# A change to a kernel

A Trainium2 kernel in raw Bass for eight cores. Each change is traced through the code before it is run; then its result is given, and at the end why.

## The inputs

From the reference program:

~~~python
D_MODEL = 1024
BATCH = 4
SEQ = 8192
DEPTH = 1
N_MEM = 256
EPS = 1e-6
MIX_WIDTH = D_MODEL
ATTN_WIDTH = MIX_WIDTH // 2
ATTN_HEAD_DIM = 64
ATTN_Q_HEADS = ATTN_WIDTH // ATTN_HEAD_DIM
ATTN_KV_HEADS = ATTN_Q_HEADS // 4
ATTN_KV_WIDTH = ATTN_KV_HEADS * ATTN_HEAD_DIM
WINDOW = 128
BLOCK = 128
HGRN_WIDTH = MIX_WIDTH - ATTN_WIDTH
HGRN_VAL_DIM = 128
HGRN_HEADS = HGRN_WIDTH // HGRN_VAL_DIM
HGRN_KEY_DIM = 128
HGRN_FDIM = HGRN_HEADS * HGRN_KEY_DIM
CHUNK = 64
IN_SPLITS = (ATTN_WIDTH, ATTN_KV_WIDTH, ATTN_KV_WIDTH, HGRN_FDIM, HGRN_FDIM, HGRN_WIDTH, HGRN_WIDTH)
IN_PROJ_WIDTH = sum(IN_SPLITS)
CA_HEADS = 4
CA_HEAD_DIM = D_MODEL // CA_HEADS
CA_WIDTH = CA_HEADS * CA_HEAD_DIM
D_FF = 2816
CONV_WIDTH = 3
def setup_inputs(seed: int = 0) -> dict:
    key = jax.random.key(seed)
    ks = jax.random.split(key, 24)
    f32 = jnp.float32
    def w(k, shape, fan_in):
        return jax.random.normal(k, shape, f32) * (fan_in ** -0.5)
    def gain(k, shape):
        return 1.0 + 0.01 * jax.random.normal(k, shape, f32)
    return {
        "x": jax.random.normal(ks[0], (BATCH, SEQ, D_MODEL), f32),
        "mem": jax.random.normal(ks[1], (BATCH, N_MEM, D_MODEL), f32),
        "mix_pre_norm": gain(ks[2], (DEPTH, D_MODEL)),
        "w_in": w(ks[3], (DEPTH, D_MODEL, IN_PROJ_WIDTH), D_MODEL),
        "attn_sinks": 0.5 * jax.random.normal(ks[4], (DEPTH, ATTN_Q_HEADS), f32),
        "hgrn_lb_logits": 0.1 * jax.random.normal(ks[5], (DEPTH + 1, HGRN_FDIM), f32),
        "hgrn_out_norm": gain(ks[6], (DEPTH, HGRN_VAL_DIM)),
        "w_out": w(ks[7], (DEPTH, MIX_WIDTH, D_MODEL), MIX_WIDTH),
        "mix_post_norm": gain(ks[8], (DEPTH, D_MODEL)),
        "ca_pre_norm": gain(ks[9], (DEPTH, D_MODEL)),
        "mem_norm": gain(ks[10], (DEPTH, D_MODEL)),
        "ca_wq": w(ks[11], (DEPTH, D_MODEL, CA_WIDTH), D_MODEL),
        "ca_wk": w(ks[12], (DEPTH, D_MODEL, CA_WIDTH), D_MODEL),
        "ca_wv": w(ks[13], (DEPTH, D_MODEL, CA_WIDTH), D_MODEL),
        "ca_wo": w(ks[14], (DEPTH, CA_WIDTH, D_MODEL), CA_WIDTH),
        "ca_post_norm": gain(ks[15], (DEPTH, D_MODEL)),
        "ffn_pre_norm": gain(ks[16], (DEPTH, D_MODEL)),
        "ffn_w_up": w(ks[17], (DEPTH, D_MODEL, 2 * D_FF), D_MODEL),
        "ffn_conv_w": w(ks[18], (DEPTH, CONV_WIDTH, 2 * D_FF), CONV_WIDTH),
        "ffn_conv_b": 0.01 * jax.random.normal(ks[19], (DEPTH, 2 * D_FF), f32),
        "ffn_w_down": w(ks[20], (DEPTH, D_FF, D_MODEL), D_FF),
        "ffn_post_norm": gain(ks[21], (DEPTH, D_MODEL)),
    }
~~~

## The kernel

This version passes the check below. Parts that the changes do not touch are left out, as marked.

~~~python
import numpy as np
from collections import deque
from contextlib import ExitStack
import concourse.bass as bass
import concourse.mybir as mybir
from concourse.bass_utils import run_bass_kernel_spmd
F32 = mybir.dt.float32
BF16 = mybir.dt.bfloat16
AF = mybir.ActivationFunctionType
ALU = mybir.AluOpType
AX = mybir.AxisListType
D = 1024
# ... lines 13 to 18 left out
RING = 8
NCB = 5
NPRE = 31
SIZES = [3, 4, 4, 4, 4, 4, 4, 4]
XBUF = 8
def slot_table():
    names = [f"ck{c}" for c in range(8)] + [f"cv{c}" for c in range(8)]
    names += [f"wq{c}" for c in range(8)] + [f"co{c}" for c in range(8)]
    names += [f"f{h}" for h in range(4)] + [f"i{s}" for s in range(4)] + ["k", "v"]
    names += [f"qh{h}" for h in range(4)] + [f"gh{h}" for h in range(4)] + [f"q{c}" for c in range(4)]
    names += [f"wo{n}{s}" for n in range(2) for s in range(4)]
    names += [f"up{c}" for c in range(2 * NPAIR)]
    names += [f"dn{n}_{s}" for n in range(2) for s in range(11)]
    return {n: i for i, n in enumerate(names)}
# ... lines 33 to 39 stand in the diff
    sub = W[rows][:, n * 512:(n + 1) * 512]
    return sub.reshape(2, 128, 512).transpose(1, 0, 2).reshape(128, 1024)
def build_wslots(inp):
    w_in = np.asarray(inp["w_in"][0], np.float32)
    ws = np.zeros((NSLOT, 128, 1024), np.float32)
    ar = np.arange(128)
    a64 = np.arange(64)
    for c in range(4):
        ws[SLOTS[f"q{c}"]] = _stationary(w_in, np.concatenate([c * 64 + a64, (c + 4) * 64 + a64]))
    ws[SLOTS["k"]] = _stationary(w_in, 512 + ar)
    ws[SLOTS["v"]] = _stationary(w_in, 640 + ar)
    for h in range(4):
        ws[SLOTS[f"qh{h}"]] = _stationary(w_in, 768 + h * 128 + ar)
        ws[SLOTS[f"f{h}"]] = _stationary(w_in, 1280 + h * 128 + ar)
        ws[SLOTS[f"gh{h}"]] = _stationary(w_in, 2304 + h * 128 + ar)
    for s in range(4):
        ws[SLOTS[f"i{s}"]] = _moving(w_in[:, 1792:2304], slice(s * 256, s * 256 + 256), 0)
    w_out = np.asarray(inp["w_out"][0], np.float32)
    rows = np.concatenate([np.concatenate([c * 64 + a64, (c + 4) * 64 + a64]) for c in range(4)] + [512 + np.arange(512)])
    dn = np.asarray(inp["ffn_w_down"][0], np.float32)
    for n in range(2):
        for s in range(4):
            ws[SLOTS[f"wo{n}{s}"]] = _moving(w_out, rows[s * 256:s * 256 + 256], n)
        for s in range(11):
            ws[SLOTS[f"dn{n}_{s}"]] = _moving(dn, slice(s * 256, s * 256 + 256), n)
    cq = np.asarray(inp["ca_wq"][0], np.float32)
    ck = np.asarray(inp["ca_wk"][0], np.float32)
    cv = np.asarray(inp["ca_wv"][0], np.float32)
    co = np.asarray(inp["ca_wo"][0], np.float32)
    for c in range(8):
        ws[SLOTS[f"ck{c}"]] = _stationary(ck, c * 128 + ar)
        ws[SLOTS[f"cv{c}"]] = _stationary(cv, c * 128 + ar)
        ws[SLOTS[f"wq{c}"]] = cq[:, c * 128:(c + 1) * 128].T
        ws[SLOTS[f"co{c}"]] = co[c * 128:(c + 1) * 128]
    up = np.asarray(inp["ffn_w_up"][0], np.float32)
    for c in range(2 * NPAIR):
        ws[SLOTS[f"up{c}"]] = _stationary(up, c * 128 + ar)
    return ws
# ... lines 78 to 114 left out
class Signal:
    def __init__(self, nc, es, name):
        self.sem = es.enter_context(nc.semaphore(name))
        self.n = 0
        self.at = {}
    def up(self, key, by=1):
        self.n += by
        self.at[key] = self.n
        return by
    def due(self, key):
        return self.sem, self.at[key]
class Waits:
# ... lines 127 to 129 left out
    def wait_ge(self, sig, key):
        v = sig.at[key]
        if self.seen.get(id(sig), 0) < v:
            self.seen[id(sig)] = v
            self.e.wait_ge(sig.sem, v)
    def due(self, sig, key):
        self.seen[id(sig)] = max(self.seen.get(id(sig), 0), sig.at[key])
        return sig.due(key)
class Banks:
# ... lines 139 to 144 left out
    def take(self, key, sig, done):
        bank, free = self.free.popleft()
        self.free.append((bank, (sig, done)))
# ... lines 148 to 152 left out
    def then_inc(self, sem, by=1):
        return self
# ... lines 155 to 164 left out
def weave(a, b, lead=1.0):
    ta, tb = sum(c for c, _ in a) or 1, sum(c for c, _ in b) or 1
    out, i, j, pa, pb = [], 0, 0, 0.0, 0.0
    while i < len(a) or j < len(b):
        if j >= len(b) or (i < len(a) and pa / ta <= lead * pb / tb):
            pa += a[i][0]
            out.append(a[i])
            i += 1
        else:
            pb += b[j][0]
            out.append(b[j])
            j += 1
    return out
def front(g, nblk):
# ... lines 179 to 189 left out
    s += [(0, ("PRa", g, 0)), (0, ("PRa", g, 1)), (40 * n, ("IV", g)), (0, ("PRb", g, 0))]
    s += [(8 * n, ("Q", g, c)) for c in range(4)] + [(8 * n, ("K", g)), (0, ("PRb", g, 1))]
    S1, H1, S2, H2, H3, H4 = (lambda b, m=m, c=c: (c, (m, g, b)) for m, c in (
        ("S1", 8), ("H1", 4), ("S2", 9), ("H2", 2), ("H3", 4), ("H4", 1)))
    N2, T2, C2, N3, T3 = (lambda b, m=m, c=c: (c, (m, g, b)) for m, c in (
        ("N2", 0), ("T2", 4), ("C2", 4), ("N3", 0), ("T3", 4)))
    W, C1, C3 = (lambda p, m=m: (16 * min(2, nblk), (m, g, p)) for m in ("W", "C1", "C3"))
    roll = (0, ("ROLL", g))
    if nblk == 1:
        s += [S1(0), H1(0), S2(0), H2(0), roll, H3(0), H4(0), W(0), N2(0), T2(0), C1(0), C2(0), C3(0), N3(0), T3(0)]
        return s
    s += [S1(0), H1(0), S2(0), H2(0), S1(1), H1(1), H3(0), H4(0), S2(1), H2(1), S1(2), H1(2), H3(1), H4(1),
          S2(2), H2(2), W(0), S1(3), H1(3), H3(2), H4(2), N2(0), N2(1), S2(3), H2(3), roll, T2(0), T2(1), H3(3), H4(3),
          C1(0), W(1), C2(0), C2(1), N2(2), N2(3), C3(0), T2(2), T2(3), C1(1), N3(0), C2(2), N3(1), C2(3),
          T3(0), T3(1), C3(1), N3(2), N3(3), T3(2), T3(3)]
    return s
# ... lines 206 to 212 stand in the diff
            s += [(0, ("XL", g + 1, b)) for b in range(NB)]
    for n in range(2):
# ... lines 215 to 221 stand in the diff
        if p:
# ... lines 223 to 228 stand in the diff
            for i in range(m):
                pre.append((4, ("PT", p + 1, i)))
                if i == 0 and m > 3:
                    pre.append((0, ("PN", p + 1, 3)))
    for i in range(SIZES[-1]):
        pre += [(2, ("PK", len(SIZES) - 1, i)), (2, ("PU", len(SIZES) - 1, i))]
    pre.append((0, ("YI",)))
    ca = [(0, ("MN", 0)), (0, ("MN", 1)), (4, ("MT", 0)), (4, ("MT", 1))]
# ... lines 237 to 243 stand in the diff
    for g in range(nmain):
        f = ffn(g, g + 1 >= nmain)
        if g + 1 < nmain:
            k = f.index((16, ("U", g, 4)))
            steps += [(0, ("COR", g))] + f[:k] + weave(front(g + 1, NB), f[k:], 1.08)
        else:
            steps += [(0, ("COR", g))] + f
    return [s for _, s in steps]
def build_program(TH):
    nmain = TH // 512
    nc = bass.Bass("TRN2", target_bir_lowering=False)
    xp = nc.dram_tensor("xp", [NPRE, 128, D], F32, kind="ExternalInput").ap()
    xm = nc.dram_tensor("xm", [1 + 4 * nmain, 128, D], F32, kind="ExternalInput").ap()
    mem = nc.dram_tensor("mem", [2, 128, D], F32, kind="ExternalInput").ap()
    ws = nc.dram_tensor("wslots", [NSLOT, 128, 1024], F32, kind="ExternalInput").ap()
    vecs_d = nc.dram_tensor("vecs", [128, NVEC], F32, kind="ExternalInput").ap()
    gains_d = nc.dram_tensor("gains", [6, 128, D], F32, kind="ExternalInput").ap()
# ... lines 261 to 263 left out
    wb = nc.dram_tensor("wb", [NSLOT + 16, 128, 1024], BF16, kind="Internal").ap()
    es = ExitStack()
    def sb(shape, dt, name):
        return es.enter_context(nc.sbuf_tensor("t_" + name, list(shape), dt))
    X = [sb([128, D], F32, f"X{i}") for i in range(XBUF)]
# ... lines 269 to 290 left out
    ring = [sb([128, 1024], BF16, f"ring{i}") for i in range(RING)]
# ... lines 292 to 318 left out
    MIXPRE, FFNPRE, MIXPOST, CAPOST, FFNPOST = gain
# ... lines 320 to 325 left out
    pw = aT[:].rearrange("p j n -> p (j n)")[:, 0:10240].rearrange("p (s n) -> p s n", n=1024)
    PW = {"f": 0, "i": 4, "k": 8, "v": 9}
    KmT = qT[:].rearrange("p a n -> p (a n)").rearrange("p (c m) -> p c m", m=256)
    kp = [kt, qs]
    vt = [vtok, gs]
    front_banks = Banks([es.enter_context(nc.psum_tensor(f"fbank{i}", [128, 512], F32)) for i in range(3)])
    ffn_all = [es.enter_context(nc.psum_tensor(f"ubank{i}", [128, 512], F32)) for i in range(4)]
    ffn_banks = Banks(ffn_all[:3])
    UB = ffn_all[3]
    tbank = Banks([es.enter_context(nc.psum_tensor("tbank", [128, 1024], BF16))])
    anybank = ffn_all[0]
    tany = tbank.first[0]
# ... lines 338 to 360 stand in the diff
    def xid(g, b):
        return NPRE + (0 if g < 0 else 1 + 4 * g + b)
    def pid(p, b):
        return sum(SIZES[:p]) + b
    def pair(g, p):
        return [0] if g < 0 else [2 * p, 2 * p + 1]
    def numbered():
        n = 0
        for s in steps:
            keys = {"PN": 1, "MN": 1, "N1": 1, "N2": 1, "N3": 1}.get(s[0], 0)
            if keys:
                order[s] = n
                n += 1
            elif s[0] == "C1":
# ... lines 375 to 380 left out
    TURN = {"PN": "PT", "MN": "MT", "N1": "T1", "N2": "T2", "N3": "T3", "P": "C2"}
# ... lines 382 to 387 left out
    for s in steps:
        if s[0] == "U":
            npairs[s[1], s[2]] = len(npairs)
    pair_of = {i: s for s, i in npairs.items()}
    gelu_of = {}
    for g in range(nmain):
        done = 0
        for s in steps:
            if s[0] == "G" and s[1] == g:
                for j in range(done, s[2] + 1):
                    gelu_of[g, j] = s[2]
                done = s[2] + 1
# ... lines 400 to 405 stand in the diff
        def weights(name):
# ... lines 407 to 418 stand in the diff
                if i == 0 and free:
                    m._wait_ge(*free)
            m.then_inc(mm.sem, mm.up(key))
        def turn(key, src, n, ready, sig, done):
            t, free = tbank.take(key, sig, done)
            W.wait_ge(*ready)
            for k in range(n):
                m = e.transpose(t[:, k * 128:(k + 1) * 128], src(k), ident[:])
                if k == 0 and free:
                    m._wait_ge(*free)
            m.then_inc(mm.sem, mm.up(key))
# ... lines 430 to 437 left out
        def pn(*a):
            pass
        def pt(p, b):
            turn_tile(("PT", p, b), ("PN", p, b))
        def pkv():
            W.wait_ge(dve, ("PT", 0, 0))
            b, free = front_banks.take(("PK0",), act, ("PK0",))
            W.wait_ge(pwin, "pw")
            group(b[:, 0:128], [(pw[:, PW["k"], k * 128:(k + 1) * 128], hT[:, k, 0:128]) for k in range(8)], ("PK0",), free)
            b, free = front_banks.take(("PV0",), dve, ("PV0",))
# ... lines 448 to 457 stand in the diff
        def pk(p, b):
            turn(("PK", p, b), lambda h: kp[p % 2][:, h, b * 128:(b + 1) * 128], 4, (dve, ("kp", p, 3)), act, ("PK", p, b))
        def pu(p, b):
            W.wait_ge(act, ("PK", p, b))
            W.wait_ge(act, ("PI", p, b))
            for h in range(4):
                m = e.matmul(UB[:, h * 128:(h + 1) * 128], ktok[b % 2][:, h * 128:(h + 1) * 128],
                             vt[p % 2][:, b, h * 128:(h + 1) * 128], start=p == 0 and b == 0 and h == 0,
                             stop=p == len(SIZES) - 1 and b == SIZES[p] - 1 and h == 3, skip_group_check=True)
            m.then_inc(mm.sem, mm.up(("PU", p, b)))
# ... lines 468 to 471 left out
        def ck(c, m="CK", name="ck"):
# ... lines 473 to 477 left out
        def cv(c):
            ck(c, "CV", "cv")
        def af(h):
            ww = [weights(f"wq{2 * h + d}") for d in range(2)]
# ... lines 482 to 511 left out
        def iv(g):
# ... lines 513 to 521 left out
            used(*[j for _, j in ii], jv)
# ... lines 523 to 526 left out
        def s1(g, b):
# ... lines 528 to 530 left out
            for i, mk in enumerate((mp, mask[0])):
                pb = []
                for v in range(2):
                    o, free = front_banks.take(("S1", g, b, i, v), act, ("S1", g, b, i, v))
                    pb.append(o)
# ... lines 536 to 574 left out
        def h2(g, b):
            W.wait_ge(act, ("H1", g, b))
            W.wait_ge(act, (g, "i", b))
            o, free = front_banks.take(("U", g, b), dve, ("Y", g, b))
# ... lines 579 to 583 left out
            m.then_inc(mm.sem, mm.up(("U", g, b)))
# ... lines 585 to 615 left out
        def w(g, p):
# ... lines 617 to 619 left out
            rows(g, "W", p, lambda n, s: f"wo{n}{s}",
# ... lines 621 to 623 left out
        def c1(g, p):
            W.wait_ge(dve, ("T2", g, pair(g, p)[-1]))
            rows(g, "C1", p, lambda n, s: f"A{n}{s}", lambda b, c: hTc[b % 2][:, c, :], act)
        def c2(g, b):
            turn_tile(("C2", g, b), ("P", g, b))
        def c3(g, p):
            W.wait_ge(dve, ("C2", g, pair(g, p)[-1]))
            rows(g, "C3", p, lambda n, s: f"B{n}{s}", lambda b, c: hTc[b % 2][:, c, :], dve)
        def t3(g, b):
            turn_tile(("T3", g, b), ("N3", g, b))
        def uh_(j):
            ww = [weights(f"up{c}") for c in (j, NPAIR + j)]
            W.wait_ge(dve, ("T3", -1, 0))
            o, free = ffn_banks.take(("UH", j), act, ("UH", j))
            for i, (w_, _) in enumerate(ww):
# ... lines 639 to 645 left out
        def u(g, j):
            W.wait_ge(dve, ("T3", g, NB - 1))
            for c in (j, NPAIR + j):
                w_, jw = weights(f"up{c}")
                o, free = ffn_banks.take(("U", g, "ffn", c), dve, ("tap2", g, c))
                group(o[:], [(w_[:, k_ * 128:(k_ + 1) * 128], hTf[:, k_, :]) for k_ in range(8)], ("U", g, "ffn", c), free)
                used(jw)
        def d(g, n, s):
            if s == 0:
                at["d"] = [ffn_banks.take(("D", g, n, b), dve, ("DE", g, n, b)) for b in range(NB)]
            w_, j = weights(f"dn{n}_{s}")
            for i in range(2):
                W.wait_ge(pool, ("aT", g, 2 * s + i))
                for b, (o, free) in enumerate(at["d"]):
# ... lines 660 to 668 left out
        W.wait_ge(masks_in, "masks")
        W.wait_ge(dve, "ones")
        W.wait_ge(act, "esink")
        does = {"PT": pt, "PKV": pkv, "PF": pf, "PI": pi, "PK": pk, "PU": pu, "YI": yi, "MT": mt, "CK": ck, "CV": cv,
                "AF": af, "BF": bf, "T1": t1_, "F": f, "QH": qh, "GH": gh, "IV": iv, "Q": q, "K": k, "S1": s1, "S2": s2,
                "H1": h1, "H2": h2, "H3": h3, "H4": h4, "W": w, "T2": t2, "C1": c1, "C2": c2, "C3": c3, "T3": t3,
                "UH": uh_, "U": u, "D": d}
        for i, s in enumerate(steps):
            at["step"] = i
            if s[0] in does:
                does[s[0]](*s[1:])
    def scalar(e):
        W = Waits(e)
# ... lines 682 to 692 left out
        def square(bank, key, accum):
# ... lines 694 to 696 left out
            squares.append(("ss", *key))
# ... lines 698 to 701 left out
        def fb(key):
            return front_banks.of.get(key, anybank)
        def ub(key):
            return ffn_banks.of.get(key, anybank)
        def pn(p, b):
            i = pid(p, b)
            W.wait_ge(xin[i % XBUF], i)
            norm(("PN", p, b), X[i % XBUF][:])
        def pkv():
            from_bank(kT[:, 0:128], fb(("PK0",))[:, 0:128], AF.Copy, ("PK0",), ("PK0",))
        def pf(p, h):
            N = SIZES[p] * 128
# ... lines 714 to 716 left out
        def pi(p, b):
            if p > 1 and b < SIZES[p - 2]:
                W.wait_ge(mm, ("PU", p - 2, b))
            from_bank(vt[p % 2][:, b, :], fb(("PI", p, b))[:], AF.Copy, ("PI", p, b), ("PI", p, b))
        def pk(p, b):
# ... lines 722 to 724 left out
            elif p:
                W.wait_ge(mm, ("PU", p - 1, SIZES[p - 1] - 1))
            from_bank(ktok[b % 2][:], tany[:, 0:512], AF.Copy, ("PK", p, b), ("PK", p, b))
        def mn(i):
            W.wait_ge(memin, "mem")
            norm(("MN", i), tpost[:, i, :])
        def ck(c):
# ... lines 732 to 741 left out
        def bf(h):
            for n in range(2):
                for mh in range(2):
                    W.wait_ge(folded, "A1")
                    from_bank(stage[:, 4 * n + h, mh * 512:(mh + 1) * 512], ub(("BF", h, n, mh))[:], AF.Copy,
                              ("BF", h, n, mh), ("BF", h, n, mh))
        def n1(g, b):
            i = xid(g, b)
            W.wait_ge(xin[i % XBUF], i)
            norm(("N1", g, b), X[i % XBUF][:])
        def f(g, h):
            if g < 0:
                W.wait_ge(dve, ("kp", len(SIZES) - 1, 3))
# ... lines 755 to 758 left out
        def qh(g, h):
            N = nblk(g) * 128
            if g < 0:
                W.wait_ge(mm, ("PK", len(SIZES) - 1, SIZES[-1] - 1))
# ... lines 763 to 765 left out
        def gh(g, h):
            N = nblk(g) * 128
            if g < 0:
                W.wait_ge(mm, ("PU", len(SIZES) - 1, SIZES[-1] - 1))
# ... lines 770 to 778 left out
        def iv(g):
            for b in range(nblk(g)):
                if g < 0:
                    W.wait_ge(mm, ("PU", len(SIZES) - 1, SIZES[-1] - 1))
# ... lines 783 to 785 left out
        def prb(g, hp):
# ... lines 787 to 789 left out
            if g >= 0:
                W.wait_ge(dve, ("X", g - 1, "C3", nblk(g - 1) - 1))
# ... lines 792 to 801 left out
        def k(g):
            N = nblk(g) * 128
            if g >= 0:
                W.wait_ge(pool, ("ROLL", g - 1))
# ... lines 806 to 821 left out
        def h1(g, b):
            if b > 1:
                W.wait_ge(mm, ("U", g, b - 2))
# ... lines 825 to 842 left out
        def post(g, tag, p):
            o = 8 if tag == "C3" else 0
# ... lines 845 to 856 left out
        def n2(g, b):
            W.wait_ge(dve, ("X", g, "W", b))
            norm(("N2", g, b), X[xid(g, b) % XBUF][:])
        def c1(g, p):
            if p or g >= 0:
                W.wait_ge(dve, ("P", g, pair(g, p - 1)[-1]) if p else ("P", g - 1, nblk(g - 1) - 1))
            for n in range(2):
                for b in pair(g, p):
                    for i in range(2):
                        hh = 2 * n + i
                        e.activation(out=P[:, b % 2, hh * 256:(hh + 1) * 256], in_=fb(("C1", g, b, n))[:, i * 256:(i + 1) * 256],
                                     func=AF.Exp, scale=1.0 / 16.0, bias=nmx[:, b % 2, hh:hh + 1],
                                     accum_out=den[:, b % 2, hh:hh + 1])._wait_ge(*W.due(dve, ("nmx", g, b, n))).then_inc(
                                         act.sem, act.up(("C1", g, b, n)))
        def c3(g, p):
            post(g, "C3", p)
        def n3(g, b):
            W.wait_ge(dve, ("X", g, "C3", b))
            norm(("N3", g, b), X[xid(g, b) % XBUF][:])
        def uh_(j):
# ... lines 877 to 883 stand in the diff
            if i >= NCB:
                W.wait_ge(pool, ("aT", *pair_of[i - NCB]))
            if j == 0:
                W.wait_ge(pool, ("COR", g))
            for a, c in enumerate((j, NPAIR + j)):
                key = ("U", g, "ffn", c)
                from_bank(cbuf[:, i % NCB, a, :], ub(key)[:], AF.Identity, key, ("c0", g, c),
                          bias=vecs[:, V_CB + c:V_CB + c + 1], scale=vecs[:, V_CW + 88 + c:V_CW + 88 + c + 1])
                from_bank(uh[:, c, :], ub(key)[:, 510:512], AF.Copy, key, ("u", g, c))
        def gelu(g, k_):
            for j in batch[g, k_]:
                c = cbuf[:, npairs[g, j] % NCB, 0, :]
                e.activation(out=c, in_=c, func=AF.Gelu_apprx_tanh)._wait_ge(*W.due(pool, ("cor", g, j))).then_inc(
                    act.sem, act.up(("gelu", g, j)))
        def de(g, n):
            for b in range(NB):
                square(ub(("D", g, n, b))[:], ("D", g, n, b), fs[:, n, b:b + 1])
        def fp(g):
            e.activation(out=fs[:, 3, :], in_=fs[:, 2, :], func=AF.Ln, bias=EPS, scale=1.0 / D)._wait_ge(
                *W.due(dve, ("sum", "D", g))).then_inc(act.sem, act.up(("ln", "D", g)))
            e.activation(out=fs[:, 4, :], in_=fs[:, 3, :], func=AF.Exp, scale=-0.5)._wait_ge(
                *W.due(act, ("ln", "D", g))).then_inc(act.sem, act.up(("rs", "D", g)))
        W.wait_ge(cin, "rest")
        e.activation(out=esink[:], in_=cbuf[0:2, 0, 0, :], func=AF.Exp).then_inc(act.sem, act.up("esink"))
        e.activation(out=lbt, in_=lbt, func=AF.Exp)._wait_ge(*W.due(dve, "lbt")).then_inc(act.sem, act.up("lb1"))
        e.activation(out=lbt, in_=lbt, func=AF.Ln, bias=1.0, scale=1.0)._wait_ge(*W.due(act, "lb1")).then_inc(
            act.sem, act.up("lb2"))
        e.activation(out=lbt, in_=lbt, func=AF.Exp, scale=-1.0)._wait_ge(*W.due(act, "lb2")).then_inc(act.sem, act.up("lb3"))
# ... lines 912 to 918 stand in the diff
    def vector(e):
        W = Waits(e)
        def fb(key):
            return front_banks.of.get(key, anybank)
        def ub(key):
            return ffn_banks.of.get(key, anybank)
        def from_bank(o, bank, key, done):
            e.tensor_copy(o, bank)._wait_ge(*W.due(mm, key)).then_inc(dve.sem, dve.up(done))
        def norm(key, x, gain_):
            c = order[key] % 32
            t = hr[order[key] % 3]
            before = tile_before(key)
            if before:
                W.wait_ge(mm, before)
            if gain_ is None:
                e.tensor_scalar(t[:], x, st[:, 2, c:c + 1], None, ALU.mult)._wait_ge(*W.due(act, key)).then_inc(
                    dve.sem, dve.up(key))
            else:
                e.scalar_tensor_tensor(t[:], x, st[:, 2, c:c + 1], gain_[:], ALU.mult, ALU.mult)._wait_ge(
                    *W.due(act, key)).then_inc(dve.sem, dve.up(key))
# ... lines 939 to 944 stand in the diff
                W.wait_ge(mm, ("PI", p - 1, SIZES[p - 1] - 1))
            turned_to(hT[:, :, b * 128:(b + 1) * 128], ("PT", p, b))
        def pkv():
            from_bank(Vw[:, 0, :], fb(("PV0",))[:, 0:128], ("PV0",), ("PV0",))
        def pf(p, h):
            N = SIZES[p] * 128
            if p == 0:
                e.memset(bb[:, h, 0:1], 1.0).then_inc(dve.sem, dve.up(("W0", p, h)))
            else:
                M = SIZES[p - 1] * 128
                e.tensor_copy(bb[:, h, 0:1], bb[:, h, M:M + 1])._wait_ge(*W.due(dve, ("kp", p - 1, h))).then_inc(
# ... lines 956 to 961 left out
            if p > 1:
                W.wait_ge(mm, ("PK", p - 2, SIZES[p - 2] - 1))
            e.scalar_tensor_tensor(kp[p % 2][:, h, :N], th[:, h, :N], -1.0, bb[:, h, 0:N], ALU.add, ALU.mult)._wait_ge(
                *W.due(dve, ("scan", p, h))).then_inc(dve.sem, dve.up(("kp", p, h)))
        def yi():
            W.wait_ge(mm, ("PU", len(SIZES) - 1, SIZES[-1] - 1))
            e.tensor_copy(Y[:], UB[:].rearrange("p (h v) -> p h v", v=128)).then_inc(dve.sem, dve.up(("YI",)))
        def mn(i):
            W.wait_ge(memgain, "mem")
# ... lines 971 to 973 left out
        def n1(g, b):
            norm(("N1", g, b), X[xid(g, b) % XBUF][:], MIXPRE)
        def t1_(g, b):
            if g < 0:
                W.wait_ge(mm, ("PI", len(SIZES) - 1, SIZES[-1] - 1))
# ... lines 979 to 996 left out
        def iv(g):
            for b in range(nblk(g)):
                if g >= 0:
                    W.wait_ge(pool, ("ROLL", g - 1))
                from_bank(Vw[:, b + 1, :], fb((g, "v", b))[:, 0:128], (g, "v", b), (g, "v", b))
        def prb(g, hp):
# ... lines 1003 to 1036 left out
        def h2(g, b):
# ... lines 1038 to 1048 left out
            e.tensor_tensor(Y[:], fb(("U", g, b))[:].rearrange("p (h v) -> p h v", v=128), z3, ALU.add)._wait_ge(
                *W.due(mm, ("U", g, b))).then_inc(dve.sem, dve.up(("Y", g, b)))
# ... lines 1051 to 1057 left out
        def post(g, tag, p, gain_):
            o = 8 if tag == "C3" else 0
# ... lines 1060 to 1069 left out
            for b in pair(g, p):
                x = X[xid(g, b) % XBUF]
# ... lines 1072 to 1076 left out
        def n2(g, b):
            norm(("N2", g, b), X[xid(g, b) % XBUF][:], None)
        def t2(g, b):
            if g >= 0 and b < 2:
                W.wait_ge(mm, ("C3", g - 1, nblk(g - 1) - 1, 1))
            elif b > 1:
                W.wait_ge(mm, ("C3", g, b - 2, 1))
            turned_to(hTc[b % 2][:], ("T2", g, b))
        def c1(g, p):
            for n in range(2):
                for b in pair(g, p):
                    key = ("C1", g, b, n)
# ... lines 1089 to 1093 left out
            for b in pair(g, p):
# ... lines 1095 to 1099 left out
                e.reciprocal(rd[:, b % 2, :], den[:, b % 2, :])._wait_ge(*W.due(act, ("C1", g, b, 1))).then_inc(
# ... lines 1101 to 1104 left out
        def c2(g, b):
            W.wait_ge(mm, ("C1", g, b, 1))
            turned_to(hTc[b % 2][:], ("C2", g, b))
        def c3(g, p):
            post(g, "C3", p, CAPOST)
        def n3(g, b):
            norm(("N3", g, b), X[xid(g, b) % XBUF][:], FFNPRE)
        def t3_(g, b):
            if g < 0:
                W.wait_ge(mm, ("BF", 3, 1, 1))
            elif g == 0:
                W.wait_ge(mm, ("UH", NPAIR - 1))
# ... lines 1117 to 1123 stand in the diff
                cc = cbuf[:, i % NCB, a, :]
                e.scalar_tensor_tensor(cc[:, 1:512], o[:, 0:511], vecs[:, V_CW + 44 + c:V_CW + 44 + c + 1], cc[:, 1:512],
                                       ALU.mult, ALU.add)._wait_ge(*W.due(act, ("u", g, c))).then_inc(
                                           dve.sem, dve.up(("tap1", g, c)))
                e.scalar_tensor_tensor(cc[:, 2:512], o[:, 0:510], vecs[:, V_CW + c:V_CW + c + 1], cc[:, 2:512],
                                       ALU.mult, ALU.add)._wait_ge(*W.due(dve, ("tap1", g, c))).then_inc(
                                           dve.sem, dve.up(("tap2", g, c)))
        def de(g, n):
            h = slice(n * 512, (n + 1) * 512)
            W.wait_ge(pool, ("aT", g, NPAIR - 1))
            for b in range(NB):
                e.tensor_tensor(tD[:, b, n, :], ub(("D", g, n, b))[:], FFNPOST[:, h], ALU.mult)._wait_ge(
                    *W.due(act, ("ss", "D", g, n, b))).then_inc(dve.sem, dve.up(("DE", g, n, b)))
        def fp(g):
            e.tensor_tensor(fs[:, 2, :], fs[:, 0, :], fs[:, 1, :], ALU.add).then_inc(dve.sem, dve.up(("sum", "D", g)))
            W.wait_ge(dve, ("DE", g, 1, NB - 1))
            for b in range(NB):
                x = X[xid(g, b) % XBUF]
# ... lines 1142 to 1145 left out
        e.memset(rmask[:], 1.0).then_inc(dve.sem, dve.up("ones"))
        e.memset(rmask[:].rearrange("p (c t) -> p c t", t=128)[:, :, 0:1], 0.0)._wait_ge(*W.due(dve, "ones")).then_inc(
            dve.sem, dve.up("ones"))
        e.memset(dK[:, :, 0:1], 1.0).then_inc(dve.sem, dve.up("ones"))
        W.wait_ge(cin, "rest")
        e.tensor_tensor(lbt, vecs[:, V_LB + 4:V_LB + 8], vecs[:, V_LB:V_LB + 4], ALU.subtract).then_inc(
            dve.sem, dve.up("lbt"))
        W.wait_ge(act, "lb3")
        e.tensor_scalar(lbA, lbt, 0.5, 0.5, ALU.mult, ALU.add).then_inc(dve.sem, dve.up("lb"))
        e.tensor_scalar(lbB, lbt, -0.5, 0.5, ALU.mult, ALU.add).then_inc(dve.sem, dve.up("lb"))
        e.tensor_scalar(nB, lbB, -float(128 ** -0.5), None, ALU.mult)._wait_ge(*W.due(dve, "lb")).then_inc(
# ... lines 1157 to 1163 stand in the diff
    def gpsimd(e):
        W = Waits(e)
        def roll(g):
            n = nblk(g)
            W.wait_ge(mm, ("S2", g, n - 1))
            e.tensor_copy(kT[:, 0:128], kT[:, n * 128:(n + 1) * 128]).then_inc(pool.sem, pool.up(("rollk", g)))
            e.tensor_copy(Vw[:, 0, :], Vw[:, n, :]).then_inc(pool.sem, pool.up(("ROLL", g)))
        def prb(g, hp):
            if hp == 0:
                if g >= 0:
                    W.wait_ge(dve, ("gv", g - 1, 1))
                    e.tensor_copy(dK[:, :, 0:1], dK[:, :, nblk(g - 1):nblk(g - 1) + 1]).then_inc(
                        pool.sem, pool.up(("dK0", g)))
                else:
                    pool.at["dK0", g] = pool.n
        def corr(g):
            W.wait_ge(act, ("u", g - 1, 2 * NPAIR - 1) if g else ("UH", NPAIR - 1))
            if g:
                W.wait_ge(pool, ("cor", g - 1, NPAIR - 1))
            w0 = vecs[:, V_CW:V_CW + 44]
            w1 = vecs[:, V_CW + 44:V_CW + 88]
            e.tensor_tensor(cot[:, :, 0], uh[:, :, 0], w0, ALU.mult).then_inc(pool.sem, pool.up(("cot", g)))
            e.tensor_tensor(cot[:, :, 1], uh[:, :, 1], w1, ALU.mult).then_inc(pool.sem, pool.up(("cot", g)))
# ... lines 1187 to 1193 stand in the diff
                cc = cbuf[:, i % NCB, a, 0:2]
                e.tensor_tensor(cc, cc, cor[:, c, :], ALU.add)._wait_ge(*W.due(dve, ("tap2", g, c))).then_inc(
                    pool.sem, pool.up(("cor", g, j)))
        def gelu(g, k_):
            if g:
                W.wait_ge(mm, ("D", g - 1, 1, NB - 1))
            else:
                W.wait_ge(mm, ("PI", len(SIZES) - 1, SIZES[-1] - 1))
            for j in batch[g, k_]:
                i = npairs[g, j] % NCB
                e.tensor_tensor(aT[:, j, :], cbuf[:, i, 0, :], cbuf[:, i, 1, :], ALU.mult)._wait_ge(
                    *W.due(act, ("gelu", g, j))).then_inc(pool.sem, pool.up(("aT", g, j)))
        def fp(g):
            for b in range(NB):
                i = xid(g, b)
                W.wait_ge(dve, ("X", g, "D", b))
                e.dma_start(out=out[4 * g + b], in_=X[i % XBUF][:]).then_inc(xout[i % XBUF].sem, xout[i % XBUF].up(i, 16))
        e.dma_start(out=ident[:], in_=cst_d[0]).then_inc(masks_in.sem, masks_in.up("masks", 16))
        for i in range(4):
# ... lines 1213 to 1242 stand in the diff
            e.dma_start(out=X[i % XBUF][:], in_=src).then_inc(xin[i % XBUF].sem, xin[i % XBUF].up(i, 16))
        def pn(p, b):
            i = pid(p, b) + XBUF
            if i <= NPRE + NB:
                load(i, xp[i] if i < NPRE else xm[i - NPRE], dve, ("PN", p, b))
        def xl(g, b):
            i = xid(g, b)
            if g > 1:
                load(i, xm[i - NPRE], xout[i % XBUF], i - XBUF)
            elif i - XBUF < NPRE:
                load(i, xm[i - NPRE], dve, ("PN", len(SIZES) - 1, i - XBUF - sum(SIZES[:-1])))
            else:
                load(i, xm[i - NPRE], dve, ("N3", -1, 0))
        def stored(name, n, key):
            W.wait_ge(act, key)
            i = FOLD[f"{name}{n}0"]
            e.dma_start(out=wb[i:i + 4].rearrange("s p n -> p s n"), in_=stage[:, 4 * n:4 * n + 4, :]).then_inc(
                folded.sem, folded.up(f"{name}{n}", 16))
        def af(h):
            if h % 2:
                stored("A", h // 2, ("AF", h, 3))
        def bf(h):
            if h == 3:
                stored("B", 0, ("BF", h, 0, 1))
                stored("B", 1, ("BF", h, 1, 1))
# ... lines 1268 to 1275 stand in the diff
        e.dma_start(out=FFNPOST[:], in_=gains_d[5]).then_inc(memgain.sem, memgain.up("mem", 16))
# ... lines 1277 to 1286 stand in the diff
            e.wait_ge(o.sem, o.n if o.n else 1)
    for program in (tensor, scalar, vector, gpsimd, sync):
        program(Count())
    for s in signals:
        s.n = 0
        s.at = dict(s.at)
    for b in (front_banks, ffn_banks, tbank):
        b.restart()
    block = es.enter_context(nc.Block())
    block.tensor(tensor)
    block.scalar(scalar)
# ... lines 1298 to 1300 left out
    es.close()
    return nc
def run_cores(inputs, trace=False):
    x = np.asarray(inputs["x"], np.float32)
    mem = np.asarray(inputs["mem"], np.float32)
    B, T, _ = x.shape
    TH = T // 2
    ws = build_wslots(inputs)
# ... lines 1309 to 1312 left out
    for c in range(2 * B):
# ... lines 1314 to 1318 left out
        xp = np.ascontiguousarray(xs[:128 * NPRE][::-1]).reshape(NPRE, 128, D)
        xm = np.ascontiguousarray(xs[128 * NPRE:]).reshape(-1, 128, D)
        cst, sk = build_cst(half, sinks)
        in_maps.append({"xp": xp, "xm": xm, "mem": np.ascontiguousarray(mem[b]).reshape(2, 128, D), "wslots": ws,
# ... lines 1323 to 1329 left out
def kernel(**inputs):
    out, _ = run_cores(inputs)
    return out
~~~

## The check

Each version is built for the chip and then run in the instruction-level simulator with its race detector on. The run must end, and the outputs must be finite and agree with the reference within bounds. A version can fail by a data race, a semaphore race, a deadlock, NaN or inf, wrong values, a read of memory that it has not written, or a refusal by the build. The simulator fills memory that was never written with NaN and refuses most reads of bytes that still belong to an earlier tile. The race detector takes semaphore waits and drains, with what follows from them, as order. Queue order serves between TensorE's matmuls and transposes, except in the row-tile case below; on another engine it does not order a compute instruction's write after an earlier compute instruction's read, whatever the distance. It also counts as data races, when nothing orders them, two engines on one PSUM bank and 32-partition quadrant, reads included; two matmuls from different row tiles of one tiling mode into one bank and quadrant; and two Pool instructions in which different Q7 cores both read or both write the same 16 partitions, the cores being counted from each operand's start partition. A wait on an engine's compute instruction covers its earlier compute instructions. Most reads of SBUF or PSUM bytes last written under another tensor's name are refused, padding included.

## Change 1, to the kernel above

~~~diff
--- before.py
+++ after.py
@@ -33,7 +33,8 @@
 SLOTS = slot_table()
 NSLOT = len(SLOTS)
 FOLD = {f"{m}{n}{s}": NSLOT + i for i, (m, n, s) in enumerate((m, n, s) for m in "AB" for n in range(2) for s in range(4))}
-CAST = [("ck", 0, 16), ("wq", 16, 32), ("in", 32, 54), ("wo", 54, 62), ("up0", 62, 84), ("up1", 84, 106), ("dn", 106, 128)]
+ONCE = SLOTS["f0"]
+CAST = range(SLOTS["f0"], SLOTS["up0"], 2)
 def _stationary(W, cols):
     return W[:, cols].reshape(8, 128, 128).transpose(1, 0, 2).reshape(128, 1024)
 def _moving(W, rows, n):
@@ -206,7 +207,7 @@
 def ffn(g, last):
     s = []
     for j in range(NPAIR):
-        s.append((16, ("U", g, j)))
+        s += [(16, ("U", g, j)), (0, ("V", g, j))]
         if j % 3 == 2 or j == NPAIR - 1:
             s.append((0, ("G", g, j)))
         if j == 2 and g and not last:
@@ -215,7 +216,7 @@
         s += [(8, ("D", g, n, q)) for q in range(11)] + [(0, ("DE", g, n))]
     return s + [(0, ("FP", g))]
 def plan(nmain):
-    pre = [(0, ("PN", 0, b)) for b in range(SIZES[0])] + [(4, ("PT", 0, b)) for b in range(SIZES[0])] + [(3, ("PKV",))]
+    pre = [(0, ("PN", 0, b)) for b in range(SIZES[0])] + [(4, ("PT", 0, b)) for b in range(SIZES[0])]
     for p, n in enumerate(SIZES):
         a = [(2 * n, ("PF", p, h)) for h in range(4)] + [(8, ("PI", p, b)) for b in range(n)]
         b = []
@@ -223,6 +224,8 @@
             for i in range(SIZES[p - 1]):
                 b += [(2, ("PK", p - 1, i)), (2, ("PU", p - 1, i))]
         pre += weave(b, a, 1.1)
+        if p == 0:
+            pre.append((3, ("PKV",)))
         if p + 1 < len(SIZES):
             m = SIZES[p + 1]
             pre += [(0, ("PN", p + 1, i)) for i in range(3)]
@@ -237,7 +240,8 @@
     ca += [(4, ("CK", c)) for c in range(8)] + [(4, ("CV", c)) for c in range(8)]
     ca += [(8, ("AF", h)) for h in range(4)] + [(8, ("BF", h)) for h in range(4)]
     k = next(i for i, (_, s) in enumerate(pre) if s == ("PF", 1, 0))
-    steps = pre[:k] + weave(ca, pre[k:], 1.15)
+    cast = [(1, ("CAST", i)) for i in CAST]
+    steps = pre[:k] + weave(cast, weave(ca, pre[k:], 1.15), 1.1)
     steps += front(-1, 1)
     steps += [(0, ("XL", 1, b)) for b in range(NB)]
     steps += weave([(16, ("UH", j)) for j in range(NPAIR)], front(0, NB), 1.1)
@@ -338,23 +342,29 @@
     cin = Signal(nc, es, "constants_in")
     masks_in = Signal(nc, es, "masks_in")
     memin = Signal(nc, es, "mem_in")
+    pregain = Signal(nc, es, "mix_pre_gain_in")
     memgain = Signal(nc, es, "mem_gain_in")
     postgain = Signal(nc, es, "ffn_post_gain_in")
-    pwin = Signal(nc, es, "prefix_weights_in")
-    cast = {n: Signal(nc, es, f"cast_{n}") for n, _, _ in CAST}
+    pwf = Signal(nc, es, "prefix_gate_weights_in")
+    pwin = Signal(nc, es, "prefix_other_weights_in")
+    cast = Signal(nc, es, "mixer_weights_cast")
     folded = Signal(nc, es, "folded_stored")
     win = [Signal(nc, es, f"weights_in{i}") for i in range(RING)]
+    cwin = [Signal(nc, es, f"cast_weights_in{i}") for i in range(RING)]
+    back = [Signal(nc, es, f"weights_kept{i}") for i in range(RING)]
     xin = [Signal(nc, es, f"x_in{i}") for i in range(XBUF)]
     xout = [Signal(nc, es, f"x_out{i}") for i in range(XBUF)]
     mm = Signal(nc, es, "matmuls_done")
     act = Signal(nc, es, "scalar_wrote")
     dve = Signal(nc, es, "vector_wrote")
     pool = Signal(nc, es, "gpsimd_wrote")
-    signals = [cin, masks_in, memin, memgain, postgain, pwin, *cast.values(), folded, *win, *xin, *xout, mm, act, dve, pool]
+    signals = [cin, masks_in, memin, pregain, memgain, postgain, pwf, pwin, cast, folded, *win, *cwin, *back, *xin, *xout, mm, act, dve, pool]
     for s in signals:
         s.at = Table()
     steps = plan(nmain)
     stream = []
+    first_use = {}
+    last_use = {}
     order = {}
     def nblk(g):
         return 1 if g < 0 else NB
@@ -400,6 +410,27 @@
     batch = {}
     for (g, j), k in gelu_of.items():
         batch.setdefault((g, k), []).append(j)
+    def cast_on_the_way(j):
+        name = stream[j]
+        if name in FOLD:
+            return False
+        i = SLOTS[name]
+        return i < ONCE or (i >= SLOTS["up0"] and name not in stream[:j])
+    def arrival(j):
+        return (cwin if cast_on_the_way(j) else win)[j % RING]
+    def kept(j):
+        return cast_on_the_way(j) and SLOTS[stream[j]] >= ONCE
+    def fetches(mine):
+        at = {}
+        for j in range(len(stream)):
+            if cast_on_the_way(j) == mine:
+                at.setdefault(last_use[j - RING] + 1 if j >= RING else 0, []).append(j)
+        return at
+    def slot_free(W, j):
+        if j >= RING:
+            W.wait_ge(mm, ("w", j - RING))
+            if kept(j - RING):
+                W.wait_ge(back[j % RING], j - RING)
     def tensor(e):
         W = Waits(e)
         at = {"w": 0}
@@ -407,12 +438,14 @@
             j = at["w"]
             at["w"] += 1
             if len(stream) <= j:
-                stream.append((at["step"], name))
-            W.wait_ge(win[j % RING], j)
+                stream.append(name)
+                first_use[j] = at["step"]
+            W.wait_ge(arrival(j), j)
             return ring[j % RING], j
         def used(*js):
             for j in js:
                 mm.at["w", j] = mm.n
+                last_use[j] = at["step"]
         def group(o, pairs, key, free):
             for i, (l, r) in enumerate(pairs):
                 m = e.matmul(o, l, r, start=i == 0, stop=i == len(pairs) - 1)
@@ -448,10 +481,12 @@
             group(b[:, 0:128], [(hT[:, k, 0:128], pw[:, PW["v"], k * 128:(k + 1) * 128]) for k in range(8)], ("PV0",), free)
         def pf(p, h):
             N = SIZES[p] * 128
+            W.wait_ge(pwf, "f")
             W.wait_ge(dve, ("PT", p, SIZES[p] - 1))
             b, free = front_banks.take(("PF", p, h), act, ("PF", p, h))
             group(b[:, :N], [(pw[:, PW["f"] + h, k * 128:(k + 1) * 128], hT[:, k, :N]) for k in range(8)], ("PF", p, h), free)
         def pi(p, b):
+            W.wait_ge(pwin, "pw")
             o, free = front_banks.take(("PI", p, b), act, ("PI", p, b))
             group(o[:], [(hT[:, k, b * 128:(b + 1) * 128], pw[:, PW["i"] + k // 2, (k % 2) * 512:(k % 2 + 1) * 512])
                          for k in range(8)], ("PI", p, b), free)
@@ -877,7 +912,7 @@
             for i, c in enumerate((j, NPAIR + j)):
                 from_bank(uh[:, c, :], ub(("UH", j))[:, 2 * i:2 * i + 2], AF.Copy, ("UH", j), ("UH", j) if i else ("UH", j, 0),
                           scale=vecs[:, V_HF:V_HF + 1])
-        def u(g, j):
+        def v_(g, j):
             i = npairs[g, j]
             if j < NCB and g:
                 W.wait_ge(dve, ("X", g - 1, "D", NB - 1))
@@ -912,7 +947,7 @@
         does = {"PN": pn, "PKV": pkv, "PF": pf, "PI": pi, "PK": pk, "MN": mn, "CK": ck, "CV": cv, "AF": af, "BF": bf,
                 "N1": n1, "F": f, "QH": qh, "GH": gh, "PRa": pra, "IV": iv, "PRb": prb, "K": k, "S1": s1, "S2": s2,
                 "H1": h1, "H2": h2, "H3": h3, "H4": h4, "W": w, "N2": n2, "C1": c1, "C3": c3, "N3": n3, "UH": uh_,
-                "U": u, "G": gelu, "DE": de, "FP": fp}
+                "V": v_, "G": gelu, "DE": de, "FP": fp}
         for s in steps:
             if s[0] in does:
                 does[s[0]](*s[1:])
@@ -939,6 +974,7 @@
         def turned_to(o, key):
             from_bank(o, tany[:].rearrange("p (k t) -> p k t", t=128), key, key)
         def pn(p, b):
+            W.wait_ge(pregain, "in")
             norm(("PN", p, b), X[pid(p, b) % XBUF][:], MIXPRE)
         def pt(p, b):
             if p:
@@ -1117,7 +1153,7 @@
             else:
                 W.wait_ge(mm, ("U", g - 1, "ffn", 2 * NPAIR - 1))
             turned_to(hTf[:, :, b * 128:(b + 1) * 128], ("T3", g, b))
-        def u(g, j):
+        def v_(g, j):
             i = npairs[g, j]
             for a, c in enumerate((j, NPAIR + j)):
                 o = ub(("U", g, "ffn", c))
@@ -1157,7 +1193,7 @@
             dve.sem, dve.up("lb"))
         does = {"PN": pn, "PT": pt, "PKV": pkv, "PF": pf, "YI": yi, "MN": mn, "MT": mt, "N1": n1, "T1": t1_, "PRa": pra,
                 "IV": iv, "PRb": prb, "Q": q, "S2": s2, "H1": h1, "H2": h2, "H4": h4, "W": w, "N2": n2, "T2": t2,
-                "C1": c1, "C2": c2, "C3": c3, "N3": n3, "T3": t3_, "U": u, "DE": de, "FP": fp}
+                "C1": c1, "C2": c2, "C3": c3, "N3": n3, "T3": t3_, "V": v_, "DE": de, "FP": fp}
         for s in steps:
             if s[0] in does:
                 does[s[0]](*s[1:])
@@ -1187,7 +1223,7 @@
             e.tensor_tensor(cor[:, :, 1], uh[:, :, 1], w0, ALU.mult).then_inc(pool.sem, pool.up(("cot", g)))
             e.tensor_tensor(cor[:, :, 0], cot[:, :, 0], cot[:, :, 1], ALU.add)._wait_ge(*W.due(pool, ("cot", g))).then_inc(
                 pool.sem, pool.up(("COR", g)))
-        def u(g, j):
+        def v_(g, j):
             i = npairs[g, j]
             W.wait_ge(pool, ("COR", g))
             for a, c in enumerate((j, NPAIR + j)):
@@ -1213,30 +1249,43 @@
             e.dma_start(out=mask[i][:], in_=cst_d[1 + i]).then_inc(masks_in.sem, masks_in.up("masks", 16))
         e.dma_start(out=sel[:], in_=cst_d[6, 0:2, :]).then_inc(masks_in.sem, masks_in.up("masks", 16))
         s0 = SLOTS["f0"]
-        for a in range(0, 10, 2):
+        for a in (0, 2):
+            e.dma_start(out=pw[:, a:a + 2, :], in_=ws[s0 + a:s0 + a + 2].rearrange("s p n -> p s n")).then_inc(
+                pwf.sem, pwf.up("f", 16))
+        for a in (4, 6, 8):
             e.dma_start(out=pw[:, a:a + 2, :], in_=ws[s0 + a:s0 + a + 2].rearrange("s p n -> p s n")).then_inc(
                 pwin.sem, pwin.up("pw", 16))
-        for n, a, b in CAST:
-            for i in range(a, b, 2):
-                e.dma_start(out=wb[i:i + 2], in_=ws[i:i + 2]).then_inc(cast[n].sem, cast[n].up("all", 16))
-        does = {"ROLL": roll, "PRb": prb, "COR": corr, "U": u, "G": gelu, "FP": fp}
-        for s in steps:
+        def cast_(i):
+            e.dma_start(out=wb[i:i + 2], in_=ws[i:i + 2]).then_inc(cast.sem, cast.up("all", 16))
+        mine = fetches(True)
+        does = {"ROLL": roll, "PRb": prb, "COR": corr, "V": v_, "G": gelu, "FP": fp, "CAST": cast_}
+        for i, s in enumerate(steps):
+            for j in mine.get(i, []):
+                slot_free(W, j)
+                e.dma_start(out=ring[j % RING][:], in_=ws[SLOTS[stream[j]]]).then_inc(
+                    cwin[j % RING].sem, cwin[j % RING].up(j, 16))
             if s[0] in does:
                 does[s[0]](*s[1:])
     def sync(e):
         W = Waits(e)
-        at = {"w": 0}
         def fetch(j):
-            name = stream[j][1]
-            if j >= RING:
-                W.wait_ge(mm, ("w", j - RING))
+            name = stream[j]
+            slot_free(W, j)
             if name in FOLD:
                 W.wait_ge(folded, name[:2])
                 i = FOLD[name]
             else:
                 i = SLOTS[name]
-                W.wait_ge(next(cast[n] for n, a, b in CAST if a <= i < b), "all")
+                if i < SLOTS["up0"]:
+                    W.wait_ge(cast, "all")
+                else:
+                    k = stream.index(name)
+                    W.wait_ge(back[k % RING], k)
             e.dma_start(out=ring[j % RING][:], in_=wb[i]).then_inc(win[j % RING].sem, win[j % RING].up(j, 16))
+        def keep(j):
+            W.wait_ge(cwin[j % RING], j)
+            e.dma_start(out=wb[SLOTS[stream[j]]], in_=ring[j % RING][:]).then_inc(
+                back[j % RING].sem, back[j % RING].up(j, 16))
         def load(i, src, sig, key):
             if key:
                 W.wait_ge(sig, key)
@@ -1268,8 +1317,10 @@
                 e.dma_start(out=FFNPOST[:], in_=gains_d[4]).then_inc(postgain.sem, postgain.up("in", 16))
         e.dma_start(out=vecs[:], in_=vecs_d).then_inc(cin.sem, cin.up("rest", 16))
         e.dma_start(out=cbuf[0:2, 0, 0, :], in_=sink_d).then_inc(cin.sem, cin.up("rest", 16))
-        e.dma_start(out=MIXPRE[:], in_=gains_d[0]).then_inc(cin.sem, cin.up("rest", 16))
-        for i in range(XBUF):
+        for i in range(3):
+            load(i, xp[i], None, None)
+        e.dma_start(out=MIXPRE[:], in_=gains_d[0]).then_inc(pregain.sem, pregain.up("in", 16))
+        for i in range(3, XBUF):
             load(i, xp[i], None, None)
         for i in (1, 2, 3):
             e.dma_start(out=gain[i][:], in_=gains_d[i]).then_inc(memgain.sem, memgain.up("mem", 16))
@@ -1277,10 +1328,16 @@
         e.dma_start(out=cmask[:], in_=cst_d[5]).then_inc(memgain.sem, memgain.up("mem", 16))
         e.dma_start(out=tpost[:, :, :], in_=mem.rearrange("b p n -> p b n")).then_inc(memin.sem, memin.up("mem", 16))
         does = {"PN": pn, "XL": xl, "AF": af, "BF": bf}
+        mine = fetches(False)
+        keeps = {}
+        for j in first_use:
+            if kept(j):
+                keeps.setdefault(first_use[j], []).append(j)
         for i, s in enumerate(steps):
-            while at["w"] < len(stream) and stream[at["w"]][0] == i:
-                fetch(at["w"])
-                at["w"] += 1
+            for j in mine.get(i, []):
+                fetch(j)
+            for j in keeps.get(i, []):
+                keep(j)
             if s[0] in does:
                 does[s[0]](*s[1:])
         for o in xout:
~~~

### Trace

1. Hunks in order.
- `CAST` becomes slots f0..up0-1 in pairs; `ONCE = SLOTS["f0"]`.
- `ffn`: a zero-cost `V` step follows each `U`. `plan`: `PKV` moves behind the p=0 weave, and `CAST` steps are woven into the prologue.
- New signals `pregain`, `pwf`, `cwin[8]`, `back[8]`; `cast` becomes one signal.
- New helpers `cast_on_the_way`, `arrival`, `kept`, `fetches`, `slot_free`; `stream` now holds names; `first_use` and `last_use` hold steps.
- Tensor: waits on `arrival(j)`, `pwf`, `pwin`. Scalar, vector and gpsimd: `u` becomes `v_`. Vector `pn` waits `pregain`.
- gpsimd: `pw` loads split over two signals, `CAST` step, casting loads into `ring`. Sync: earlier fetches, `keep` of ring to `wb`, x loads reordered.

2. Slot numbers. ck 0-7, cv 8-15, wq 16-23, co 24-31, f 32-35, i 36-39, k 40, v 41, qh 42-45, gh 46-49, q 50-53, wo 54-61, up 62-105, dn 106-127. `range(32, 62, 2)` makes 15 casts, covering 32..61. Does anything read `wb` 0..31, no longer written? Sync fetches only names for which `cast_on_the_way` is false, and `i < ONCE` is always true for those slots. They are never read. For up and dn, the first use is loaded from `ws` and every later one from `wb`, after `W.wait_ge(back[k % RING], k)`. FOLD slots keep their `folded` wait. Every `wb` read therefore has a writer and a wait.

3. Legality. `ring[...]` is bf16 and `ws` is F32; the DMA is issued by gpsimd. The Trainium skill (DMA page) allows a cast during DMA only from GpSimd, which holds here. `keep` moves bf16 ring to bf16 `wb` on sync, without a cast. Shapes are [128, 1024] on both sides. Semaphores: 10 + 24 + 16 + 4 = 54, of the 256 on the core, of which some are reserved.

4. Count pass. Tensor runs first, so `stream`, `first_use` and `last_use` are complete before gpsimd and sync call `fetches`. `arrival(j)` needs only `stream[:j+1]`, which exists at that point. Could `last_use[j - RING]` be missing? The old fetch needed `("w", j - RING)`, set by the same `used`. Closed.

5. Ring hazards. Trip j=0..7: issued at step 0 by gpsimd without waits; ck0..ck7 fill slots 0..7. j=8 (cv0): step `last_use[0] + 1`, waits `("w", 0)`; ck0 is not kept, so no `back` wait. Tensor had waited `cwin[0]` before that matmul, so write after write and write after read are both ordered. Middle trip, an up slot j: gpsimd loads, tensor reads after `cwin`, sync `keep(j)` reads after `W.wait_ge(cwin[j % RING], j)`. The next owner j+8, on either queue, waits `("w", j)` and `back[j % RING], j`. The DMA's read of the ring is thus finished before the overwrite. Last trips have no successor in the slot, and only reads remain.

6. Are the new semaphores met by one set of increments? On `cwin[s]`, the next increment follows `slot_free`, which follows tensor's use and, for a kept weight, the completed `keep`. On `back[s]`, a later keep waits a later arrival, whose issue waited the earlier `back`. On `win[s]` each increment follows the previous user's matmul. `pwf` (32), `pwin` (48) and `cast` (240) are awaited only at their totals. No two in-flight DMAs can mix under one partial target here.

7. Does a queue deadlock? Fetch j stands at step `last_use[j-8] + 1`. No printed step uses more than eight weights (W, C1 and C3 use two halves by four), so j-8 was used in an earlier step than j's first use. Gpsimd fetches before its step's own work; sync does fetch, then keep, then its own work. Their waits name matmuls of earlier steps, `keep`s of earlier steps, `folded` stores of earlier steps, or arrivals issued at or before this step. A same-name refetch cannot precede its `keep`: up repeats 44 or more entries apart between `UH` and `U(0, ...)`, and dn once per group.

8. One forward wait remains: `W.wait_ge(cast, "all")`. The ring's prologue stream is CK 8, CV 8, AF 8 and, with two co each, BF 8, so j=32 is the first mixer weight and sync meets the wait right after BF(0). Weave sums: `ca` costs 16·... in detail 8 + 64 + 64 = 136. The pre part from `PF 1 0` costs 74 + 480 + 96 + 16 = 666, total 802. BF(0) falls when pre reaches 0.665·666 = 443, so near (443+104)/802 = 0.68. The last cast needs 14/15 ≤ 1.1·progress, so about 0.85. Sync's wait therefore stands before the last casts in the step order. Can gpsimd still reach them?

9. Gpsimd's loads for j=24..31 stand after AF(0)..AF(3), all before BF(0). From there to the last cast its steps are only `CAST`, and `cast_` has no wait; the next casting loads are for up weights, at UH. Sync's stall delays x loads, but gpsimd does not wait on them in that stretch. The casts issue, the wait clears, and `stored` for B follows at BF(3). The first sub-sum in step 8 is 4·2 is 8 for MT, 64 for CK and CV, 64 for AF and BF, which confirms 136. No deadlock.

10. `PKV` moved after PI(0,2). It reads `hT[:, k, 0:128]`, while vector's `pt(1, b)` overwrites hT and waits `("PI", 0, 2)`, now earlier than PKV. Is that a race? `turned_to` also waits mm for `("PT", 1, b)`, and the PT transposes stand behind PKV on TensorE. A wait on an engine's compute instruction covers its earlier compute instructions, so PKV's reads precede the write. The Trainium skill's TensorE page has matmuls complete in program order. Closed.

11. PKV's banks. Tensor takes PF×4, PI×3, PK0, PV0 from the three front banks, each with its free signal. Scalar and vector execute PKV in the same step order, so bank release follows the same sequence. PKV used to make tensor wait for `pw`; now PF waits `pwf "f"` (slots 0..3) and PI waits `pwin` (slots 4..9) before PKV. The later aT overwrite by gelu waits the last PI, which follows PKV.

12. `MIXPRE` left `cin`. Its printed readers are vector `pn`, now behind `pregain`, and `n1`, later on the same engine after that wait. `cin` readers use the recomputed total. The first three x tiles load on their own `xin`.

13. `V` may now be separated from `U` by front steps. In `weave`, a zero-cost element leaves the sums unchanged, so other steps keep their order; V(j) merely moves to just before the next ffn element. U(j+1) still follows V(j), so `ffn_banks` release by `tap2` is in order. G follows V, so `aT`, `cor` and `gelu` waits point backwards. Front's T3 waits only mm of U, not V. `npairs` reads `U` and `gelu_of` reads `G`, so indices are unchanged. A gpsimd fetch that now stands between U(j) and V(j) needs only matmuls of earlier steps.

14. Weighing. No fault was found in memory order, semaphore order, operands or sources. The riskiest new access is the overwrite of a ring slot still being copied to `wb`; `W.wait_ge(back[j % RING], j - RING)` closes it. The riskiest wait is the early `cast "all"`, released because gpsimd has no blocking work from BF(0) to its last cast. Some bodies using `weights` are left out, a small residual risk. The forecast is a pass.

Verdict before the run: it passes the check (chance of passing: 88 in 100).

### Result

The version passed the check. It also gave the right result on a Trainium2 chip.

## Why change 1 passed

A near version failed with a data race:

~~~text
RaceCondition: Single-core race (core 0)
READ(t_aT) without proper synchronization with prior op WRITE(t_aT) that updates prefix_other_weights_in to 16, but this READ only waited on prefix_other_weights_in >= 0. The prior op is SDMA packets on SWDGE queue 0 (qPoolDynamic) engines 0,1,2,3,4,5,6,7,8,9,10,11,12,13,14,15 (#8 on engine 0).
Prior Instruction I-18603 :  PL DMACopy out=[dt.bfloat16@t_aT_set+4096:[[11264, 128], [1024, 2], [1, 1024]]] in=[dt.float32@wslots_set+4718592:[[1024, 128], [131072, 2], [1, 1024]]] queue=qPoolDynamic mode=Copy oob_is_err=True cce_op=AluOpType.bypass single_packet=False ant_dge_precooked=False  update:S[prefix_other_weights_in]+=16
[cut]
~~~

From that version to this one (the hunks that bear on the fault; 6 others are left out):

~~~diff
--- before.py
+++ after.py
@@ -484,4 +487,5 @@
             group(b[:, :N], [(pw[:, PW["f"] + h, k * 128:(k + 1) * 128], hT[:, k, :N]) for k in range(8)], ("PF", p, h), free)
         def pi(p, b):
+            W.wait_ge(pwin, "pw")
             o, free = front_banks.take(("PI", p, b), act, ("PI", p, b))
             group(o[:], [(hT[:, k, b * 128:(b + 1) * 128], pw[:, PW["i"] + k // 2, (k % 2) * 512:(k % 2 + 1) * 512])
~~~

The easiest place to break was the order between the prefix weight loads and their first reader. `PKV`, whose body holds `W.wait_ge(pwin, "pw")`, now stands behind the p=0 weave, so `PI` reaches the `i` weights first. What keeps it right is the new `W.wait_ge(pwin, "pw")` at the head of `pi`.

The near version lacks that line, and the printed hunk does not touch the place of `PKV`. Its message names a read of `t_aT` that waited on `prefix_other_weights_in >= 0`, against I-18603. That DMA writes at element 4096, which is `pw` slot 4, from `wslots` element 4718592 = 36 · 131072. It is therefore the `a = 4` load of i0 and i1, bringing the count to 16. The reader is likely the first `PI` matmul, since `PW["i"]` is 4; the message does not name it.

In the kernel before the change, `PKV` stood before the weave and waited for all of `pwin`, which covered `PF` and `PI` on the same queue. The check's rule that waits make order decides the case. The Trainium skill's DMA page agrees: only the full completion count shows that data has landed.

The `cwin` split separates GpSimd from sync increments. Its need alone is not run.

The trace in hindsight. The forecast was right. Step 11 decided it: "PI waits `pwin` (slots 4..9) before PKV" is the protection whose absence raced in the near version. Step 14 ranked the overwrite of a ring slot still being copied to `wb` as the riskiest new access, and the early `cast "all"` as the riskiest wait, instead.

Step 9's "at UH" is too late for the first up loads: by step 7's own counts they stand at `last_use[j - RING] + 1`, the step after `C3` of `front(-1, 1)`, which is still behind the last cast. Recounted and correct: 15 casts, 54 semaphores, targets 32, 48 and 240, and weave sums 136, 666 and 802.

Step 8's j=32, step 7's eight weights a step and step 9's place for the next up loads rest partly on left-out bodies. The pass settles the doubts about the early `cast` wait, ring slot reuse, the `hT` overwrite and the separated `V` for the simulator. The chip run gave the right result as well.

To carry over. When a step that holds the only wait for a DMA's data is moved behind other readers of that data, check that each reader now running first carries a wait for the DMA's full count.
